# Moving the last output tile of the final region into a two-way branch on the input check, with the bf16 fallback as its Else

A Trainium2 kernel in Tile, reviewed for correctness before it was run.

## The reference

~~~python
import numpy as np
def setup_inputs():
    m, k, n = 4096, 4096, 4096
    return {
        "a": np.random.randn(m, k).astype(np.float32),
        "b": np.random.randn(k, n).astype(np.float32),
        "alpha": np.float32(0.01),
    }
def reference(a: np.ndarray, b: np.ndarray, alpha: np.float32) -> np.ndarray:
    x = np.matmul(a, b)
    return np.where(x > 0, x, alpha * x)
import numpy as _np_drawn
_drawn = setup_inputs
def setup_inputs():
    _np_drawn.random.seed(242238721)
    return _drawn()
~~~

## The kernel before

This version passed the check below.

~~~python
from contextlib import ExitStack
import concourse.bass as bass
import concourse.tile as tile
from concourse import mybir
from concourse._compat import with_exitstack
from concourse.masks import make_identity
P = 128
DT = mybir.dt.float16
BF16 = mybir.dt.bfloat16
FP32 = mybir.dt.float32
U32 = mybir.dt.uint32
SQUARE = mybir.ActivationFunctionType.Square
I32 = mybir.dt.int32
ADD = mybir.AluOpType.add
SUB = mybir.AluOpType.subtract
MULT = mybir.AluOpType.mult
MAX = mybir.AluOpType.max
MIN = mybir.AluOpType.min
LE = mybir.AluOpType.is_le
GE = mybir.AluOpType.is_ge
X = mybir.AxisListType.X
XY = mybir.AxisListType.XY
KC = 8
KW = KC * P
KU = 4
RUNS = [2, 1]
NT = 512
MT = 4
RM = MT * P
TURNS = [[0], [0, 1], [1, 2, 3], [2, 3]]
CACHED = 2
EVEN = 4.0
GREATEST = 1e7
LEAST = 1.0
@with_exitstack
def kernel_body(
    ctx: ExitStack,
    tc: tile.TileContext,
    a: bass.AP,
    b: bass.AP,
    alpha,
    out: bass.AP,
):
    nc = tc.nc
    M, K = a.shape
    K2, N = b.shape
    assert K == K2 == KU * KW
    alpha = float(alpha)
    G = M // (2 * RM)
    J = N // (2 * NT)
    small_pool = ctx.enter_context(tc.tile_pool(name="small", bufs=1))
    a_pool = ctx.enter_context(tc.tile_pool(name="ablk", bufs=2))
    x_pool = ctx.enter_context(tc.tile_pool(name="x", bufs=3))
    b_pool = ctx.enter_context(tc.tile_pool(name="bblk", bufs=2))
    a16_pool = ctx.enter_context(tc.tile_pool(name="a16", bufs=3))
    c_pool = ctx.enter_context(tc.tile_pool(name="c", bufs=2))
    dram_pool = ctx.enter_context(tc.tile_pool(name="kept", bufs=1, space=bass.MemoryType.DRAM))
    psum_pool = ctx.enter_context(tc.tile_pool(name="psum", bufs=1, space=bass.MemoryType.PSUM))
    ident = small_pool.tile([P, P], DT, name="ident")
    make_identity(nc, ident)
    ctx.enter_context(tc.manual_schedule())
    w = small_pool.tile([P, NT], DT, name="w")
    nc.vector.memset(w, 0.0)
    x = small_pool.tile([P, 8], FP32, name="x")
    nc.vector.memset(x, 0.0)
    b_two = [x_pool.tile([P, KC // 2, 2 * NT], FP32, name="b_in", tag="x") for _ in range(2)]
    b_in = [b_two[c // 4][:, c % 4, :] for c in range(KC)]
    a_in = x_pool.tile([P, MT, KW], FP32, name="a_in", tag="x")
    per = KC // RUNS[0]
    src = b[:per * P, :2 * NT].rearrange("(p c) n -> p c n", p=P)
    half = per * P // 2
    nc.sync.dma_start(a_in[:, 0, :half], a[:P, :half])
    nc.scalar.dma_start(a_in[:, 0, half:2 * half], a[:P, half:2 * half])
    nc.scalar.dma_start(b_in[0][:, :NT], src[:, 0, :NT])
    nc.sync.dma_start(b_in[0][:, NT:], src[:, 0, NT:])
    nc.scalar.activation(x, x, SQUARE)
    wp = psum_pool.tile([P, NT], FP32, name="wp", tag="ps3")
    for _ in range(11):
        nc.tensor.matmul(wp, w[:, :P], w, start=True, stop=True)
    at = {}
    bt = {}
    def new_a(g, h, u):
        if (g, h, u) not in at:
            tag = f"a{h + 1}{u // 2 + 1}"
            at[g, h, u] = a_pool.tile([P, KC // 2, RM, 2], DT, name=tag, tag=tag)
        return at[g, h, u]
    def new_b(j, u, nt):
        if (j, u, nt) not in bt:
            tag = f"b{u // 2 + 1}{nt + 1}"
            bt[j, u, nt] = b_pool.tile([P, KC, NT], DT, name=tag, tag=tag)
        return bt[j, u, nt]
    def load_a(row, k0, kw, tiles, to, dt=DT):
        kc = kw // P
        held = []
        def fetch():
            a16 = a16_pool.tile([P, 4 * tiles, kw // 4], dt, name="a16")
            for q in range(4):
                src = a[row:row + tiles * P, k0 + q * kw // 4:k0 + (q + 1) * kw // 4]
                nc.gpsimd.dma_start(a16[32 * q:32 * q + 32], src.rearrange("(g i) w -> i g w", i=32))
            held.append(a16)
        def turn(t0=0, t1=tiles):
            parts = to(t0, t1)
            n = kc // 2 // len(parts)
            src = (held[0][:, 4 * t0:4 * t1, :].rearrange("p g w -> p (g w)").bitcast(U32)
                   .rearrange("p (g j c) -> p g c j", j=32, c=kc // 2))
            for i, part in enumerate(parts):
                nc.vector.transpose(
                    part.rearrange("p c m e -> p c (m e)").bitcast(U32)
                    .rearrange("p c (g i) -> p g c i", i=32),
                    src[:, :, i * n:(i + 1) * n, :],
                )
        return fetch, turn
    def pieces_a(g, h, u, urgent=False):
        if u >= 2:
            return [whole_half(g, h, mt) for mt in range(MT) if u == 2]
        tiles = 2 * RUNS[u]
        kw = KW // RUNS[u]
        def piece(mt, tiles, r):
            def to(t0, t1):
                rows = slice((mt + t0) * P, (mt + t1) * P)
                return [new_a(g, h, u)[:, r * kw // P // 2:(r + 1) * kw // P // 2, rows, :]]
            row = ((g * 2 + h) * MT + mt) * P
            return load_a(row, u * KW + r * kw, kw, tiles, to)
        pieces = [piece(mt, tiles, r) for mt in range(0, MT, tiles) for r in range(RUNS[u])]
        if urgent:
            pieces[:1] = [piece(mt, 2, 0) for mt in range(0, MT, 2)]
        return pieces
    def whole_half(g, h, mt):
        def to(t0, t1):
            rows = slice((mt + t0) * P, (mt + t1) * P)
            return [new_a(g, h, u)[:, :, rows, :] for u in (2, 3)]
        return load_a(((g * 2 + h) * MT + mt) * P, 2 * KW, 2 * KW, 1, to)
    def b_rows(j, u, c, wide, nt=None):
        if u >= 2:
            per = 2 * KC
            k0 = 2 * KW
            c += u % 2 * KC
        else:
            per = KC // RUNS[u]
            k0 = u * KW + c // per * per * P
        n0 = j * 2 * NT + (nt or 0) * NT
        cols = slice(n0, n0 + (2 * NT if nt is None else NT))
        src = b[k0:k0 + per * P, cols].rearrange("(p c) n -> p c n", p=P)
        return src[:, c % per:c % per + wide, :]
    def load_b(j, u, c, wide, nt):
        nc.gpsimd.dma_start(new_b(j, u, nt)[:, c:c + wide, :], b_rows(j, u, c, wide, nt))
    def place(g, h, mt, j, nt):
        row = ((g * 2 + h) * MT + mt) * P
        col = (j * 2 + nt) * NT
        return out[row:row + P, col:col + NT]
    def plain(t):
        return t.rearrange("p c m e -> p (c m e)").rearrange("p (c m) -> p c m", c=KC)
    def a_cols(t, c, mt, is_plain=False):
        rows = slice(mt * P, (mt + 1) * P)
        return plain(t)[:, c, rows] if is_plain else t[:, c // 2, rows, c % 2]
    def new_bank(i):
        return psum_pool.tile([P, NT], FP32, name="ps", tag=f"ps{i}")
    stats = small_pool.tile([P, 3, 2, 16], FP32, name="stats")
    nc.gpsimd.memset(stats[:, 0], 0.0)
    nc.gpsimd.memset(stats[:, 1], 3e38)
    nc.gpsimd.memset(stats[:, 2], 0.0)
    class Measure:
        def __init__(self, which, parts, pairs, room=None):
            self.which, self.parts, self.pairs, self.room = which, parts, pairs, room
            self.held = []
        def place(self, n):
            if self.room is not None:
                return self.room[:, n]
            return a16_pool.tile([P, 2048], BF16, name="sq", tag="a16")
        def square(self, n):
            to = self.place(n)
            nc.scalar.activation(to, self.parts[n], SQUARE)
            self.held.append(to)
        def begin(self):
            for n in range(3):
                self.square(n)
        def end(self):
            total, *more = self.held
            nc.vector.tensor_add(total, total, more[0])
            self.square(3)
            nc.vector.tensor_add(total, total, more[1])
            nc.vector.tensor_add(total, total, self.held[3])
            fold(self.which, total, self.place(2), self.pairs)
    class MeasureApart(Measure):
        def load(self):
            self.loaded = [self.fetch(n) for n in range(3)]
        def fetch(self, n):
            to = self.place(n)
            half, nt, jb = self.parts
            nc.gpsimd.dma_start(
                to.bitcast(DT).rearrange("p (c n) -> p c n", n=NT),
                b_rows(jb, 2 * half + n // 2, n % 2 * 4, 4, nt))
            return to
        def square(self, n):
            to = self.loaded[n] if n < 3 else self.fetch(n)
            nc.scalar.activation(to, to.bitcast(DT), SQUARE)
            self.held.append(to)
    def fold(which, total, turned, pairs, weight=1.0):
        n = 1024
        nc.vector.tensor_add(total[:, :n], total[:, :n], total[:, n:2 * n])
        if not pairs:
            n = 512
            nc.vector.tensor_add(total[:, :n], total[:, :n], total[:, n:2 * n])
        nc.vector.transpose(turned[:, :n].bitcast(U32), total[:, :n].bitcast(U32))
        r = small_pool.tile([P, 16], FP32, name="r")
        if pairs:
            nc.vector.tensor_reduce(r, turned[:, :n].rearrange("p (b k) -> p b k", k=64), axis=X, op=ADD)
        else:
            nc.vector.tensor_reduce(
                r.rearrange("p (b e) -> p b e", e=2),
                turned[:, :n].rearrange("p (b k e) -> p b e k", k=32, e=2), axis=X, op=ADD)
        if weight != 1.0:
            nc.vector.tensor_scalar(r, r, weight, None, op0=MULT)
        for n, op in enumerate((MAX, MIN, ADD)):
            nc.vector.tensor_tensor(stats[:, n, which], stats[:, n, which], r, op)
    class MeasureFirst(Measure):
        def end(self):
            for pairs, n in ((False, 0), (True, 2)):
                if n:
                    self.square(3)
                total = self.held[n]
                nc.vector.tensor_add(total, total, self.held[n + 1])
                fold(self.which, total, self.held[n + 1], pairs, 2.0)
    def halves(t):
        t = t.rearrange("p x y -> p (x y)") if len(t.shape) == 3 else t.rearrange("p c m e -> p (c m e)")
        return [t[:, :2048], t[:, 2048:]]
    def mm(ps, h, u, mt, nt, c, first, last):
        nc.tensor.matmul(
            ps, a_cols(at[0, h, u], c, mt, (h, u) == (0, 0)), bt[0, u, nt][:, c, :],
            start=first, stop=last,
        )
    steps = [
        (t // 2, t % 2, u, i == 0, i == len(turn) - 1)
        for t, turn in enumerate(TURNS)
        for i, u in enumerate(turn)
    ]
    fetches = []
    turns = []
    new = []
    seen = {0}
    for i, (_, h, u, _, _) in enumerate(steps):
        made = pieces_a(0, h, u, i == 1) if i else []
        more = []
        if u not in seen:
            more = [lambda u=u, c=c, nt=nt: load_b(0, u, c, 2, nt)
                    for c in range(0, KC, 2) for nt in range(2)]
        seen.add(u)
        new.append(bool(more))
        fetches.append([fetch for fetch, _ in made] + more)
        turns.append([turn for _, turn in made])
    part = {}
    stores = []
    def leaky(t):
        nc.vector.scalar_tensor_tensor(t, t, alpha, t, op0=MULT, op1=MAX if alpha <= 1 else MIN)
    def spill(t, h, mt, banks):
        for nt in range(2):
            kept = part[h][:, mt, nt * NT:(nt + 1) * NT]
            if t == 0:
                if nt:
                    nc.vector.tensor_copy(kept, banks[mt, nt])
                else:
                    nc.scalar.copy(kept, banks[mt, nt])
            else:
                nc.vector.tensor_add(kept, banks[mt, nt], kept)
        if t:
            kept = part[h][:, mt, :]
            leaky(kept)
            row = (h * MT + mt) * P
            if h == 0:
                nc.sync.dma_start(out[row:row + P, :2 * NT], kept)
            else:
                stores.append((out[row:row + P, :2 * NT], kept))
    runs = RUNS[0]
    rw = per * P
    a_rounded = a_pool.tile([P, MT, KW], DT, name="a_rounded", tag="a22")
    order = [("b", 0), ("a", 0, 0, 1), ("a", 1, 0, 1), ("a", 2, 0, 1), ("a", 3, 0, 1)]
    order += [("b", 1), ("b", 2), ("a", 0, 1, 2), ("b", 3), ("a", 2, 1, 1), ("a", 3, 1, 1)]
    order += [("b", c) for c in range(4, KC)]
    for what, i, *more in order:
        if what == "a":
            r, tiles = more
            k = slice(r * rw, (r + 1) * rw)
            src = a[i * P:(i + tiles) * P, k].rearrange("(t p) k -> p t k", p=P)
            if (i, r) != (0, 0):
                nc.sync.dma_start(a_in[:, i:i + tiles, k], src)
        elif i:
            nc.sync.dma_start(b_in[i], b_rows(0, 0, i, 1)[:, 0, :])
    a0 = new_a(0, 0, 0)
    both = []
    def round_a(i, r, tiles):
        k = slice(r * rw, (r + 1) * rw)
        nc.vector.tensor_copy(a_rounded[:, i:i + tiles, k], a_in[:, i:i + tiles, k])
    def turn_a(i, r, tiles):
        k = slice(r * rw, (r + 1) * rw)
        shared = r and tiles == 1
        if shared and i == MT - 1:
            turned = both.pop()
        else:
            tag = "ps7" if r else f"ps{4 + i}"
            turned = psum_pool.tile([P, per, 2 if r else 1, P], DT, name="turned", tag=tag)
        if shared and i < MT - 1:
            both.append(turned)
        cols = a_rounded[:, :, k].rearrange("m t (p c) -> m t c p", c=per)
        for t in range(tiles):
            slot = i - (MT - 2) if shared else t
            for c in range(per):
                nc.tensor.transpose(turned[:, c, slot, :], cols[:, i + t, c, :], ident)
        if both:
            return
        first = MT - 2 if shared else i
        to = plain(a0)[:, r * per:(r + 1) * per, first * P:(i + tiles) * P]
        turned = turned.rearrange("p c t m -> p c (t m)")
        copy = nc.vector.tensor_copy if r else nc.scalar.copy
        copy(to, turned)
    def round_b(i):
        for nt, copy in ((0, nc.scalar.copy), (1, nc.vector.tensor_copy)):
            copy(new_b(0, 0, nt)[:, i, :], b_in[i][:, nt * NT:(nt + 1) * NT])
    there = {"a": [], "b": []}
    waiting = []
    late = []
    banks = {}
    open_bank = {"late": False}
    def mm0(mt, c, nt, stop=False):
        if (mt, nt) == (MT - 1, 1) and not open_bank["late"]:
            late.append(c)
            return
        started = (mt, nt) in banks
        if not started:
            banks[mt, nt] = new_bank(2 * mt + nt)
        mm(banks[mt, nt], 0, 0, mt, nt, c, not started, stop)
    def work(keep=0):
        now = waiting[:len(waiting) - keep]
        del waiting[:len(now)]
        for nt in range(2):
            for mt, c in now:
                mm0(mt, c, nt)
    def ahead(n):
        return next(m for m in range(len(order) - n) if order[n + 1 + m][0] == "b")
    round_a(*order[1][1:])
    for n, (what, i, *more) in enumerate(order):
        if what == "a":
            r, tiles = more
            if n > 1:
                round_a(i, r, tiles)
            turn_a(i, r, tiles)
            work(2 if r and ahead(n) else 0)
            there["a"] += [(i + t, r) for t in range(tiles)]
            waiting += [(i + t, c) for t in range(tiles) for c in there["b"] if c // per == r]
        else:
            round_b(i)
            work()
            there["b"].append(i)
            waiting += [(mt, i) for mt, r in there["a"] if i // per == r]
            if n < len(order) - 1:
                work(2 if ahead(n) else 1)
        if (what, i) == ("b", 3):
            nc.gpsimd.tensor_copy(x[:, :1], new_b(0, 0, 0)[:, 3, :1])
        if (what, i) == ("a", MT - 1) and more[0]:
            open_bank["late"] = True
            for c in late:
                mm0(MT - 1, c, 1)
    room = x_pool.tile([P, 4, KC // 2 * RM], BF16, name="room", tag="x")
    part[0] = x_pool.tile([P, MT, 2 * NT], FP32, name="part", tag="x")
    for fetch in fetches[1]:
        fetch()
    for nt in range(2):
        for mt, c in waiting:
            mm0(mt, c, nt, stop=c == KC - 1)
    turns[1][0](0, 1)
    for mt in range(MT):
        spill(0, 0, mt, banks)
        if mt == 0:
            turns[1][0](1, 2)
    turns[1][1]()
    turns[1][2]()
    for fetch in fetches[2]:
        fetch()
    for i in range(1, len(steps)):
        t, h, u, first, last = steps[i]
        head = 0 if not new[i] else KC // 2 if last else KC
        groups = [([(mt, c) for c in range(head) for mt in range(MT)], None)]
        if i == 1:
            head = KC // RUNS[u]
            groups = [([(mt, c) for mt in range(MT) for c in range(head)], None)]
        groups += [([(mt, c) for c in range(head, KC)], mt if last else None) for mt in range(MT)]
        following = turns[i + 1] if i + 1 < len(steps) else []
        where = [0, 3] if len(following) < 4 else range(4)
        if i > 1 and i + 1 < len(steps):
            for fetch in fetches[i + 1]:
                fetch()
        if i == 5:
            for u, nt in ((u, nt) for u in range(2) for nt in range(2)):
                for c in range(0, KC, 4):
                    load_b(1, u, c, 4, nt)
        t, h, u, first, last = steps[i]
        if first:
            banks = {(mt, nt): new_bank(2 * mt + nt) for mt in range(MT) for nt in range(2)}
            if h not in part:
                part[h] = x_pool.tile([P, MT, 2 * NT], FP32, name="part", tag="x")
        for g, (todo, leaves) in enumerate(groups):
            for mt, c in todo:
                for nt in range(2):
                    mm(banks[mt, nt], h, u, mt, nt, c, first and c == 0, last and c == KC - 1)
            for piece, turn in enumerate(following):
                if where[piece] == g:
                    turn()
            if leaves is not None:
                spill(t, h, leaves, banks)
        if i == 5:
            first_measure = Measure(0, halves(at[0, 1, 0]) + halves(at[0, 1, 1]), True, room)
            first_measure.begin()
        if i == 6:
            first_measure.end()
    kept = dram_pool.tile([KU, 2, P, KC * NT], DT, name="kept")
    regions = [(0, j) for j in range(1, J)]
    regions += [(g, j) for g in range(1, G) for j in ([2, 0, 3, 1] if g == 2 else [2, 0, 1, 3])]
    def fetch_b(i, quads):
        if i >= len(regions):
            return
        for half, nt in quads:
            for u in (2 * half, 2 * half + 1):
                fetch_unit(i, u, nt)
    def fetch_unit(i, u, nt):
        g, j = regions[i]
        half = u // 2
        t = b_pool.tile([P, KC, NT], DT, name="b", tag=f"b{half + 1}{nt + 1}")
        have_b[i, u, nt] = t
        if g and j == CACHED:
            nc.sync.dma_start(t.rearrange("p c n -> p (c n)"), kept[u, nt])
        else:
            for c in range(0, KC, 4):
                nc.gpsimd.dma_start(t[:, c:c + 4, :], b_rows(j, u, c, 4, nt))
            if j == CACHED:
                nc.sync.dma_start(kept[u, nt], t.rearrange("p c n -> p (c n)"))
    have_b = {(0, u, nt): bt[1, u, nt] for u in range(2) for nt in range(2)}
    s = {}
    first_a = at[0, 0, 0]
    def flat(t):
        if t is first_a:
            return plain(t).rearrange("p (c e) m -> p c m e", e=2)
        return t.rearrange("p c m e -> p (c m e)")
    def like(t, other):
        return t if other is first_a else t.rearrange("p c m e -> p (c m e)")
    def a_sum(to, x0, x1, op):
        if x0 is first_a or x1 is first_a:
            f = lambda t: flat(t) if t is first_a else t
        else:
            f = flat
        nc.vector.tensor_tensor(f(to), f(x0), f(x1), op)
    def new_s(g, name):
        t = x_pool.tile([P, 2, KC // 2, RM, 2], DT, name=name, tag="x")
        for k in range(2):
            s[g, name, k] = t[:, k]
        return t
    def sum_a(g, name):
        blk = lambda h, half, k: at[g, h, 2 * half + k]
        if name != "s3" and (g, name, 0) not in s:
            new_s(g, name)
        for k in range(2):
            if name == "s1":
                a_sum(s[g, "s1", k], blk(1, 0, k), blk(1, 1, k), ADD)
            elif name == "s2":
                a_sum(s[g, "s2", k], s[g, "s1", k], blk(0, 0, k), SUB)
            elif name == "s3":
                s[g, "s3", k] = blk(1, 0, k)
                a_sum(s[g, "s3", k], blk(0, 0, k), blk(1, 0, k), SUB)
            else:
                a_sum(s[g, "s4", k], blk(0, 1, k), s[g, "s2", k], SUB)
    def operand(g, name, k):
        if name[0] == "s":
            return s[g, name, k]
        return at[g, int(name[1]) - 1, 2 * (int(name[2]) - 1) + k]
    def b_sum(to, x0, x1, op):
        f = lambda t: t.rearrange("p c n -> p (c n)")
        nc.vector.tensor_tensor(f(to), f(x0), f(x1), op)
    def measure(i, which, x, y, jb=None, room=None):
        if jb is not None:
            return MeasureApart(which, (x, y, jb), False)
        if which:
            tiles = [have_b[i, 2 * x + k, y] for k in range(2)]
        else:
            tiles = [at[regions[i][0], x, 2 * y + k] for k in range(2)]
        parts = halves(tiles[0]) + halves(tiles[1])
        if tiles[0] is first_a:
            return MeasureFirst(which, parts, None)
        return Measure(which, parts, not which, room)
    def judge():
        ends = small_pool.tile([P, 3, 2], FP32, name="ends")
        for n, op in enumerate((MAX, MIN, ADD)):
            nc.vector.tensor_reduce(ends[:, n], stats[:, n], axis=X, op=op)
        lines = dram_pool.tile([P, 6], FP32, name="lines")
        nc.sync.dma_start(lines, ends.rearrange("p n w -> p (n w)"))
        line = a16_pool.tile([1, P * 6], FP32, name="line", tag="a16")
        nc.sync.dma_start(line, lines.rearrange("p k -> (p k)").rearrange("(o k) -> o k", o=1))
        by = line.rearrange("o (p n w) -> o n w p", n=3, w=2)
        most, least, total, ok, more = (
            small_pool.tile([1, 2], FP32, name=name) for name in ("most", "least", "total", "ok", "more"))
        for t, n, op in ((most, 0, MAX), (least, 1, MIN), (total, 2, ADD)):
            nc.vector.tensor_reduce(t, by[:, n], axis=X, op=op)
        nc.vector.tensor_scalar(more, least, EVEN, None, op0=MULT)
        nc.vector.tensor_tensor(ok, most, more, LE)
        for t, limit, op in ((most, GREATEST, LE), (least, LEAST, GE), (total, 1e30, LE)):
            nc.vector.tensor_scalar(more, t, limit, None, op0=op)
            nc.vector.tensor_tensor(ok, ok, more, MULT)
        good = small_pool.tile([1, 1], I32, name="good")
        nc.vector.tensor_tensor(good, ok[:, :1], ok[:, 1:], MULT)
        return good
    A11, A12, A22 = (0, 0, 0), (0, 0, 1), (0, 1, 1)
    B11, B12, B21, B22 = ((1, half, nt) for half in range(2) for nt in range(2))
    MEASURED = {
        (0, 1): (None, [A11], B12, B11), (0, 2): (B21, [B22, A22], None, A12),
        (1, 2): (None, [A11], None, None), (1, 0): (B21, [B22, A12], None, None),
        (1, 1): (B21, [B22, A22], B12, B11),
        (2, 2): (None, [A11], None, None), (2, 0): (A12, [B11 + (0,)], None, None),
        (2, 3): (B21, [B22, A22], B12, B11),
        (3, 2): (None, [A11], None, None), (3, 0): (A12, [A22], None, None),
        (3, 1): (None, [B12 + (0,)], None, None),
    }
    PRODUCTS = [("a11", 0, 0), ("a12", 1, 0), ("s2", 0, 0), ("s3", 0, 1), ("s1", 0, 0), ("a22", 1, 0), ("s4", 1, 1)]
    HALF = NT // 2
    kept_s = dram_pool.tile([4, P, KC * HALF], DT, name="kept_s")
    side = 0
    def quarter_a(t):
        return t.rearrange("p (c m e) -> p c m e", m=HALF, e=2)
    def rooms(i):
        two = [b_pool.tile([P, 2, KC * HALF], DT, name="q", tag="b12") for _ in range(2)]
        three = [a16_pool.tile([P, KC * HALF], DT, name="sq4", tag="a16") for _ in range(3)]
        tq = {2: two[0][:, 0], 1: two[0][:, 1], 4: two[1][:, 0]}
        sq = {1: three[0], 2: three[1], 3: three[2], 4: two[1][:, 1]}
        return tq, sq
    def quarters_b(i):
        return {(k, n): have_b[i, 2 + k, 1][:, :, n * HALF:(n + 1) * HALF] for k in range(2) for n in range(2)}
    def quarters_s4(g):
        return {(h, k): s[g, "s4", k][:, :, h * HALF:(h + 1) * HALF, :] for h in range(2) for k in range(2)}
    def sums_b(i, tq):
        y = quarters_b(i)
        f = lambda n: tq[n].rearrange("p (c n) -> p c n", n=HALF)
        tt = nc.vector.tensor_tensor
        tt(y[0, 1], y[1, 1], y[0, 1], SUB)
        tt(f(2), y[0, 1], y[0, 0], ADD)
        tt(f(1), y[1, 1], f(2), SUB)
        tt(f(4), y[1, 0], f(2), SUB)
    def sums_s4(g, sq):
        x = {key: q.rearrange("p c m e -> p c (m e)") for key, q in quarters_s4(g).items()}
        f = lambda n: sq[n].rearrange("p (c m) -> p c m", m=2 * HALF)
        tt = nc.vector.tensor_tensor
        tt(f(1), x[1, 0], x[1, 1], ADD)
        tt(f(2), f(1), x[0, 0], SUB)
        tt(f(3), x[0, 0], x[1, 0], SUB)
        tt(f(4), x[0, 1], f(2), SUB)
        for n in range(4):
            nc.sync.dma_start(kept_s[n], sq[n + 1])
    def next_a(g, h, half):
        made = [p for k in range(2) for p in pieces_a(g, h, 2 * half + k)]
        return made
    for i, (g, j) in enumerate(regions):
        final = i == len(regions) - 1
        turning = i + 1 < len(regions) and regions[i + 1][0] != g
        B = lambda half, nt, k: have_b[i, 2 * half + k, nt]
        ybank = 0 if i % 2 == 0 else 4
        zbank = 4 - ybank
        def product(n, banks, first):
            name, half, nt = PRODUCTS[n]
            todo = [(k, c) for k in range(2) for c in range(KC)]
            order = [(mt, k, c) for k, c in todo for mt in range(MT)]
            if final and n == 6:
                order = [(mt, k, c) for mt in range(MT) for k, c in todo]
            for mt, k, c in order:
                t = operand(g, name, k)
                nc.tensor.matmul(
                    banks[mt], a_cols(t, c, mt, t is first_a), B(half, nt, k)[:, c, :],
                    start=first and (k, c) == (0, 0), stop=(k, c) == (1, KC - 1), skip_group_check=not first,
                )
        def new_c(side):
            pairs = [c_pool.tile([P, 2, NT], FP32, name="c", tag=f"c{side}") for _ in range(2)]
            return pairs, [pairs[mt // 2][:, mt % 2, :] for mt in range(MT)]
        def keep(banks, side):
            _, kept = new_c(side)
            for mt in range(MT):
                nc.scalar.copy(kept[mt], banks[mt])
            return kept
        def quarters_product(i, y, acc, other, tq, sq):
            pairs, kept = new_c(side)
            block = lambda r, n: pairs[r][:, :, n * HALF:(n + 1) * HALF]
            b = quarters_b(i)
            x = quarters_s4(g)
            f = lambda n: tq[n].rearrange("p (c n) -> p c n", n=HALF)
            into = lambda bank: [bank[:, m * HALF:(m + 1) * HALF] for m in range(2)]
            onto = lambda r, n: [y[2 * r + m][:, n * HALF:(n + 1) * HALF] for m in range(2)]
            pair = lambda bank: bank.rearrange("p (m n) -> p m n", m=2)
            def part(xq, yq, to, first=False):
                for c in range(KC):
                    for m in range(2):
                        rows = slice(m * P, (m + 1) * P)
                        nc.tensor.matmul(
                            to[m], xq[:, c // 2, rows, c % 2], yq[:, c, :],
                            start=first and (c, m) == (0, 0), stop=c == KC - 1, skip_group_check=True,
                        )
            part(x[0, 1], b[1, 0], onto(0, 0))
            part(x[0, 0], b[0, 0], into(acc), True)
            nc.scalar.copy(block(0, 0), pair(acc))
            part(quarter_a(sq[4]), b[1, 1], onto(0, 1))
            part(quarter_a(sq[2]), f(2), into(acc))
            nc.scalar.copy(block(0, 1), pair(acc))
            part(quarter_a(sq[1]), f(1), into(other), True)
            nc.vector.tensor_add(block(0, 1), pair(other), block(0, 1))
            part(quarter_a(sq[3]), b[0, 1], into(acc))
            for n in (1, 0):
                nc.scalar.copy(block(1, n), pair(acc))
            nc.vector.tensor_add(block(1, 1), pair(other), block(1, 1))
            part(x[1, 1], f(4), onto(1, 0))
            for mt in range(MT):
                nc.vector.tensor_add(kept[mt], y[mt], kept[mt])
            return kept
        def add(acc, banks):
            for mt in range(MT):
                nc.vector.tensor_add(acc[mt], banks[mt], acc[mt])
        def leave(acc, h, nt):
            for mt in range(MT):
                leaky(acc[mt])
                nc.sync.dma_start(place(g, h, mt, j, nt), acc[mt])
        if i == 0:
            for u, nt in ((2, 0), (2, 1), (3, 0), (3, 1)):
                fetch_unit(0, u, nt)
            for to, kept_part in stores:
                nc.gpsimd.dma_start(to, kept_part)
            sum_a(g, "s1")
            sum_a(g, "s2")
        coming = {}
        if turning:
            for h in range(2):
                for half in range(2):
                    coming[h, half] = next_a(g + 1, h, half)
        def fetch_a(h, half, some=slice(None)):
            if turning:
                for fetch, turn in coming[h, half][some]:
                    fetch()
                    turn()
        y = [new_bank(ybank + mt) for mt in range(MT)]
        z = [new_bank(zbank + mt) for mt in range(MT)]
        middle, late_ones, fifth, sixth = MEASURED.get((g, j), (None, [], None, None))
        middle = middle and measure(i, *middle)
        late_ones = [measure(i, *x) for x in late_ones]
        first_of_group = i == 0 or regions[i - 1][0] != g
        next_turning = i + 2 < len(regions) and regions[i + 2][0] != g
        in_quarters = g > 0 and not turning and not next_turning and not final
        product(0, y, True)
        if middle:
            middle.begin()
        u1 = keep(y, side)
        for k in range(2):
            b_sum(B(0, 1, k), B(1, 1, k), B(0, 1, k), SUB)
            b_sum(B(0, 0, k), B(0, 1, k), B(0, 0, k), ADD)
        if middle:
            middle.end()
        apart = late_ones and isinstance(late_ones[0], MeasureApart)
        if apart:
            late_ones[0].load()
        fetch_a(0, 0)
        product(1, z, True)
        add(u1, z)
        if first_of_group:
            sum_a(g, "s3")
        leave(u1, 0, 0)
        for k in range(2):
            b_sum(B(1, 0, k), B(1, 0, k), B(0, 0, k), SUB)
        fetch_a(0, 1)
        product(2, y, False)
        if late_ones:
            late_ones[0].begin()
        u2 = keep(y, 1 - side)
        for k in range(2):
            b_sum(B(0, 0, k), B(1, 1, k), B(0, 0, k), SUB)
        if first_of_group:
            sum_a(g, "s4")
        if late_ones and not apart:
            late_ones[0].end()
        z = [new_bank(zbank + mt) for mt in range(MT)]
        product(3, z, True)
        v = keep(z, side)
        if not in_quarters:
            fetch_b(i + 1, [(0, 1)])
        fetch_a(1, 0)
        if apart:
            late_ones[0].end()
        for m in late_ones[1:]:
            m.begin()
            m.end()
        if in_quarters:
            tq, sq = rooms(i)
            if first_of_group:
                sums_s4(g, sq)
                sums_b(i, tq)
        product(4, y, False)
        a21 = None
        if turning:
            new_s(g + 1, "s1")
            t = new_s(g + 1, "s2").rearrange("p k c m e -> p (k c m e)").bitcast(BF16)
            a21 = measure(i + 1, 0, 1, 0, None, t.rearrange("p (n w) -> p n w", n=4))
            a21.begin()
        add(v, y)
        leave(v, 1, 1)
        if in_quarters and not first_of_group:
            for n in (4, 2, 1, 3):
                nc.sync.dma_start(sq[n], kept_s[n - 1])
            sums_b(i, tq)
        if a21:
            a21.end()
        if fifth:
            fifth = measure(i + 1, *fifth)
            fifth.begin()
            fifth.end()
        fetch_b(i + 1, [(0, 0)])
        if final:
            good = judge()
        product(5, z, False)
        fetch_b(i + 1, [(1, 0)])
        add(u2, z)
        fetch_a(1, 1, slice(3))
        leave(u2, 1, 0)
        if sixth:
            sixth = measure(i + sixth[0], *sixth)
            sixth.begin()
            sixth.end()
        fetch_a(1, 1, slice(3, None))
        if turning:
            for name in ("s1", "s2"):
                sum_a(g + 1, name)
        if in_quarters:
            kept_c = quarters_product(i, y, new_bank(zbank + 2), new_bank(zbank + 3), tq, sq)
            for u, nt in ((3, 1), (0, 1), (2, 1), (1, 1)):
                fetch_unit(i + 1, u, nt)
            leave(kept_c, 0, 1)
        else:
            product(6, y, False)
            fetch_b(i + 1, [(1, 1)])
            if final:
                even = nc.values_load(good[0:1, 0:1], min_val=0, max_val=1)
            _, kept_c = new_c(side)
            for mt in range(MT):
                nc.scalar.copy(kept_c[mt], y[mt])
                leaky(kept_c[mt])
                nc.sync.dma_start(place(g, 0, mt, j, 1), kept_c[mt])
        side = 1 - side
    with tc.If(even == 0):
        for m in range(M // RM):
            a_blocks = []
            for u in range(KU):
                t = a_pool.tile([P, KC // 2, RM, 2], BF16, name="a", tag=f"a{u // 2 + 1}{m % 2 + 1}")
                for mt in range(0, MT, 2):
                    to = lambda t0, t1: [t[:, :, (mt + t0) * P:(mt + t1) * P, :]]
                    fetch, turn = load_a((m * MT + mt) * P, u * KW, KW, 2, to, BF16)
                    fetch()
                    turn()
                a_blocks.append(t)
            for n in range(N // NT):
                banks = [new_bank(n % 2 * 4 + mt) for mt in range(MT)]
                cols = slice(n * NT, (n + 1) * NT)
                for u in range(KU):
                    t = b_pool.tile([P, KC, NT], BF16, name="b", tag=f"b{u // 2 + 1}{n % 2 + 1}")
                    src = b[u * KW:(u + 1) * KW, cols].rearrange("(p c) n -> p c n", p=P)
                    nc.gpsimd.dma_start(t, src)
                    for c in range(KC):
                        for mt in range(MT):
                            nc.tensor.matmul(
                                banks[mt], a_cols(a_blocks[u], c, mt), t[:, c, :],
                                start=(u, c) == (0, 0), stop=(u, c) == (KU - 1, KC - 1),
                            )
                for mt in range(MT):
                    t = c_pool.tile([P, 2, NT], FP32, name="c", tag=f"c{mt % 2}")[:, 0]
                    nc.scalar.copy(t, banks[mt])
                    leaky(t)
                    nc.sync.dma_start(out[(m * MT + mt) * P:(m * MT + mt + 1) * P, cols], t)
_INS = ['a', 'b', 'alpha']
_OUTS = [((4096, 4096), 'float32')]
_NUMBERS = {'alpha': 0.009999999776482582}
def kernel(**inputs):
    import numpy as _np
    import concourse.bacc as _bacc
    import concourse.tile as _tile
    from concourse import mybir as _mybir
    from concourse.bass_utils import run_bass_kernel_spmd as _run
    nc = _bacc.Bacc("TRN2", target_bir_lowering=False, num_devices=1)
    arrays, args = {}, []
    for name in _INS:
        if name in _NUMBERS:
            args.append(_NUMBERS[name])
            continue
        a = _np.ascontiguousarray(inputs[name])
        if a.dtype.kind in "iu":
            a = a.astype(_np.int64)
        arrays[f"in_{name}_dram"] = a
        args.append(nc.dram_tensor(f"in_{name}_dram", a.shape, _mybir.dt.from_np(a.dtype), kind="ExternalInput").ap())
    for i, (shape, dtype) in enumerate(_OUTS):
        dt = _mybir.dt.from_np(_np.dtype(dtype))
        args.append(nc.dram_tensor(f"out_{i}_dram", shape, dt, kind="ExternalOutput").ap())
    with _tile.TileContext(nc) as tc:
        kernel_body(tc, *args)
    r = _run(nc, [arrays], core_ids=[0])
    got = tuple(r.results[0][f"out_{i}_dram"] for i in range(len(_OUTS)))
    return got[0]
~~~

## The change

The kernel ends with a run-time choice: if the measured block norms are not even enough for the fast fp16 scheme, the whole product is recomputed in bf16. This version takes that branch slightly earlier, leaving the last of the final region's four row tiles to be copied, activated and stored inside the `even == 1` arm. The fallback becomes the matching `Else`. The cost of evaluating the branch can then overlap the last matmuls instead of following the last store.

~~~diff
--- before.py
+++ after.py
@@ -736,14 +736,18 @@
             fetch_b(i + 1, [(1, 1)])
             if final:
                 even = nc.values_load(good[0:1, 0:1], min_val=0, max_val=1)
             _, kept_c = new_c(side)
-            for mt in range(MT):
+            def last_tile(mt):
                 nc.scalar.copy(kept_c[mt], y[mt])
                 leaky(kept_c[mt])
                 nc.sync.dma_start(place(g, 0, mt, j, 1), kept_c[mt])
+            for mt in range(MT - 1 if final else MT):
+                last_tile(mt)
         side = 1 - side
-    with tc.If(even == 0):
+    with tc.If(even == 1) as inputs:
+        last_tile(MT - 1)
+    with inputs.Else():
         for m in range(M // RM):
             a_blocks = []
             for u in range(KU):
                 t = a_pool.tile([P, KC // 2, RM, 2], BF16, name="a", tag=f"a{u // 2 + 1}{m % 2 + 1}")
~~~

## The check

The check is the build for the chip, then a run in the instruction-level simulator with its race detector on. The run must end, and the outputs must be finite and agree with the reference within bounds. The ways it can end:

A. it passes
B. a data race: two accesses to the same memory (SBUF, PSUM or DRAM) that nothing orders, a PSUM bank conflict among them
C. a semaphore race: a wait that different increments can meet, or an increment or clear that is not ordered with a wait and can change what the wait sees
D. deadlock or hang: instructions wait on each other for ever, whether the build finds the cycle, the simulator stops, or the run times out
E. NaN or inf turns up in an output or on the way
F. wrong values: finite, but they differ from the reference by more than the check allows
G. a read of memory that was never written or still holds another tile's data, or an access out of bounds
H. the build refuses the kernel: no space, an operand or instruction that the hardware rules do not allow, or a check of the builder such as low-precision accumulation
I. the chip stops the program with an error

## The review, before the run

**Python scope.** `last_tile` is defined in the `else` of `if in_quarters`. For the final region `in_quarters` contains `not final`, so that path runs and the name is bound.
- The closure reads `kept_c`, `y`, `g` and `j` late. After the loop they still hold the final region's values: `regions[-1]` is (3, 3), and only `side` changes afterwards.
- The If arm is traced before the Else loops, which rebind only `m`, `n`, `u`, `mt`, `t` and the like.

**Coverage of `out`.** `range(MT - 1 if final else MT)` gives tiles 0 to 2 in the final region and 0 to 3 elsewhere. `last_tile(MT - 1)` stores the fourth tile at the same `place(g, 0, 3, 3, 1)`. If `even` is 0 the Else rewrites all of `out`, so the skipped tile does no harm. `min_val=0, max_val=1` makes Else exactly the old `even == 0`.

**Which arm runs.** The inputs are unit normals and each statistic sums many squares. Max over min should stay well below `EVEN = 4.0`, and both limits hold by a wide margin. The If arm should execute.

**PSUM bank read in the branch.** There are 15 regions, so i = 14, `ybank` is 0 and `y[3]` is in ps3.
- PE writes it in `product(6, y, False)`, before the branch. `nc.scalar.copy(kept_c[mt], y[mt])` reads it in the branch.
- Tile orders this as an ordinary read after write. The PE count persists because no loop back-edge resets semaphores.
- Nothing later on this path touches ps3. Starting ACT on banks 0 to 2 while PE fills bank 3 was already done before the change.

**SBUF tile written across the branch.** At i = 14 `side` is 0, so `new_c(side)` takes both c0 slots.
- `kept_c[2]` and `kept_c[3]` are the halves of `pairs[1]`. Its first write is `last_tile(2)`, outside the branch, so the slot and its wait on `v`'s stores are settled before the If.
- The store of half 0 and the ACT write of half 1 touch disjoint columns.
- Copy, `leaky` and store run on ACT, DVE and the SP queue, with tracked dependences.

**The condition value.** `values_load` still follows `product(6, ...)` and precedes the copies. `good` is computed before `product(5, ...)`. Neither moved.

**Branch form.** `inputs.Else()` directly follows its If, and nothing is emitted between them.

**Least trusted place: slots reused by the Else.** `psum_pool` has `bufs=1`, and the Else requests ps3 at n = 0, mt = 3 through `new_bank(n % 2 * 4 + mt)`. The previous owner, `y[3]`, now has its last reader in the other arm.
- Before the change every accessor of `y[3]` came before the If.
- If Tile held the release until after the whole If/Else, the Else could never get ps3 and the build would report a deadlock.
- If the release follows the last traced accessor, allocation succeeds. A PE wait on the If arm's ACT copy would then matter only on the path not taken here, unless Tile compensates the counts.
- The c0 tag is milder. `pairs[0]` is free before the branch and has a slot that can rotate. `pairs[1]` has the same cross-arm release.

No code shown settles where the release goes. The old If already needed semaphore counts reconciled between taken and skipped bodies, and If/Else is a supported form. This makes a working build more likely than not, but not certain.

**Numerics and uninitialised data.** The arithmetic is unchanged. The moved tile goes through the same three operations, and no new memory is read.

Chances: A 0.62, B 0.04, C 0.03, D 0.17, E 0.01, F 0.02, G 0.03, H 0.07, I 0.01.

Forecast: A

## The result

The version deadlocked.

~~~text
DeadlockException: Deadlock detected!
Tile ps_10906 (needed by I-10912, InstMatmult from kernel.py::769) is waiting for a slot of tag 'ps3' of pool 'psum' (bufs=1); all of that tag's slots are held by ps_10277.
Tile b_11219 (needed by I-11220, InstDMACopy from kernel.py::766) is waiting for a slot of tag 'b11' of pool 'bblk' (bufs=2); all of that tag's slots are held by b_10907, b_10941.
If the tiles on a line above must be live at the same time, raise bufs= for their tag or give some of them another tag.
  line 801, in kernel: with _tile.TileContext(nc) as tc:
~~~

## The repair

A later version passed the same check. Against the failing version:

~~~diff
--- before.py
+++ after.py
@@ -738,11 +738,12 @@
                 even = nc.values_load(good[0:1, 0:1], min_val=0, max_val=1)
             _, kept_c = new_c(side)
             def last_tile(mt):
-                nc.scalar.copy(kept_c[mt], y[mt])
                 leaky(kept_c[mt])
                 nc.sync.dma_start(place(g, 0, mt, j, 1), kept_c[mt])
-            for mt in range(MT - 1 if final else MT):
-                last_tile(mt)
+            for mt in range(MT):
+                nc.scalar.copy(kept_c[mt], y[mt])
+                if not (final and mt == MT - 1):
+                    last_tile(mt)
         side = 1 - side
     with tc.If(even == 1) as inputs:
         last_tile(MT - 1)
@@ -771,7 +772,7 @@
                                 start=(u, c) == (0, 0), stop=(u, c) == (KU - 1, KC - 1),
                             )
                 for mt in range(MT):
-                    t = c_pool.tile([P, 2, NT], FP32, name="c", tag=f"c{mt % 2}")[:, 0]
+                    t = c_pool.tile([P, 2, NT], FP32, name="c", tag=f"c{side}")[:, 0]
                     nc.scalar.copy(t, banks[mt])
                     leaky(t)
                     nc.sync.dma_start(out[(m * MT + mt) * P:(m * MT + mt + 1) * P, cols], t)
~~~

## Which parts matter

Each of these was run through the same check:

- only the part of the repair at lines 741 to 745 (from `nc.scalar.copy(kept_c[mt], y[mt])`) of the failing version: passed the check
- only the part of the repair at lines 774 to 774 (from `t = c_pool.tile([P, 2, NT], FP32, name="c", tag=f"c{mt % 2}")[:, 0]`) of the failing version: deadlocked, as before

## Why

**The holder.** The final region is i = 14, so `ybank` is 0. `y = [new_bank(ybank + mt) for mt in range(MT)]` then gives `y[3]` the tag `ps3`, which has one slot because `psum_pool` has `bufs=1`. Products 0, 2, 4 and 6 write or accumulate into it before the branch. The change puts its last reader, `nc.scalar.copy(kept_c[mt], y[mt])` for mt = 3, inside `with tc.If(even == 1) as inputs:`.

**The waiter.** Later in code order, in the Else at m = 0, n = 0, `new_bank(n % 2 * 4 + mt)` asks for `ps3` again at mt = 3.

**Matching the message by count.** Numbering tiles and instructions consecutively fits every number printed for the fallback.
- The first b tile of an even n is b_10907 and its DMA is 10908. The c = 0 matmuls are then 10909 to 10912, so I-10912 is mt = 3.
- After 32 matmuls the u = 1 tile is b_10941.
- The rest of that trip and the whole next trip end at 11214. Four banks follow, then b_11219, which is u = 0 two trips later.

ps_10277 does not fit as an earlier fallback bank. The previous `ps3` tile inside the fallback would be 312 numbers back, or 364 across a change of m; the gap is 629. The holder is therefore the last `ps3` tile before the fallback, `y[3]`.

**Who waits for whom.** A tile is released only after all its accessors, and one accessor of `y[3]` is in the If arm. The Else matmul needs the only slot while `y[3]` still holds it, and the build found nothing that frees the slot before that matmul. The second line of the message follows from the first. b_10907 and b_10941 fill both `b11` slots and feed matmuls into the missing bank, so they are never released and b_11219 cannot start.

**What the repair does.** Lines 741 to 745 cure it, and that part alone passed. All four copies out of PSUM now come before the branch, so `y[3]` has no accessor in either arm and `ps3` is free when the Else asks. This is a real cure. Both paths evacuate the bank, and only `leaky` and the store of `kept_c[3]` stay in the arm.

Line 774 has nothing to do with this fault. Alone it deadlocked as before, because it changes `c` tags and leaves the `ps3` holder in place. It moves the fallback's staging from `c0` and `c1` to `c{side}`, which is `c1` after the loop. With lines 741 to 745 alone, `pairs[1]` on tag `c0` is still accessed in the If arm, yet the check passes. `pairs[0]` has its last accessor before the branch, so `c0` keeps one slot that can rotate.

**Not settled.** Nothing printed shows where the scheduler places the release of a tile last read in one arm. The message shows only that the slot is still held when the other arm needs it. Giving the Else a different free bank, or raising `bufs`, was not run. All eight bank tags are in use with one slot each, so raising `bufs` has no spare PSUM to draw on.

## On a chip

No program reached the chip: the exception comes at `with _tile.TileContext(nc) as tc:`, where the schedule is built, before `_run`. On the Else path the skipped copy would never read the bank, so the refusal concerns slot bookkeeping rather than a shown hazard in the data. This rests on the tool message and the code; no run on a chip is shown.

## The review in hindsight

The review named the exact place. It called "slots reused by the Else" least trusted, cited `bufs=1` and `ps3`, and said "If Tile held the release until after the whole If/Else, the Else could never get ps3 and the build would report a deadlock". It still forecast A, with D at 0.17.

The step that went wrong was "The old If already needed semaphore counts reconciled between taken and skipped bodies, and If/Else is a supported form." That concerns waits and syntax, not slots, and it was taken as support without checking that the old kernel exercised the new situation.

It had not. The old branch body used only tiles it allocated itself, so no outer tile was ever accessed inside an arm. The old pass was therefore no evidence on cross-arm release. The code showed more: the last reader of `y[3]` sits on a path the Else never takes, and the Else must have that single slot. Nothing shown promised a release between the arms that holds on both paths, so D deserved a larger share.

Its remark that the c0 tag is "milder" was right, as the partial run shows.

## What to carry to other kernels

When work moves into one arm of a run-time branch, list the outer tiles it touches and check whether the other arm needs a slot of the same tag. With `bufs=1` the sibling arm can find that slot held for good; with a second slot free, the same pattern passed here. Copying the PSUM bank out before the branch cured it here; for each outer tile still touched in an arm, count the slots its tag leaves to the other arm. An earlier pass says nothing of this if the old branch touched no outer tiles.
